# A change to a kernel

A Trainium2 kernel in raw Bass. Each change is traced through the code before it is run; then its result is given, and at the end why.

## The inputs

From the reference program:

~~~python
D_MODEL = 1024
BATCH = 1
SEQ = 512
DEPTH = 2
CHUNK = 64
Q_BLOCK = 128
N_MIXERS = 2
SB_HEADS = 16
SB_HEAD_DIM = D_MODEL // SB_HEADS
DIFF_HEADS = 8
DIFF_HEAD_DIM = D_MODEL // (2 * DIFF_HEADS)
DIFF_V_DIM = 2 * DIFF_HEAD_DIM
ROPE_THETA = 500000.0
ROT_DIM = DIFF_HEAD_DIM // 4
D_FF = -(-8 * D_MODEL // (3 * 256)) * 256
EPS = 1e-6
NEG_INF = -1e30
N_SB = (DEPTH + 1) // 2
N_DIFF = DEPTH // 2
DEPTH_2 = 1
NORM_EPS = 1e-6
POOL_WINDOWS = (2, 4, 8, 16)
POOL_GROUPS = 4
POOL_WIDTH = D_MODEL // 2
POOL_GROUP_DIM = POOL_WIDTH // POOL_GROUPS
ATTN_HEADS = 8
ATTN_HEAD_DIM = 64
ATTN_WIDTH = ATTN_HEADS * ATTN_HEAD_DIM
SSD_HEAD_DIM = 64
SSD_WIDTH = D_MODEL
SSD_HEADS = SSD_WIDTH // SSD_HEAD_DIM
SSD_GROUPS = 2
SSD_STATE = 128
SSD_CONV = 4
SSD_CHUNK = 128
SSD_CONV_CH = SSD_WIDTH + 2 * SSD_GROUPS * SSD_STATE
N_BRANCH = 3
FFN_DIM = 2816
FFN_CONV = 3
IN_TOTAL = sum(IN_SPLITS)
_drawn_inputs = setup_inputs
def setup_inputs(seed=0):
    out = dict(first_inputs(seed))
    for name, value in second_inputs(seed + 1).items():
        if name != "x":
            out[name + "_2"] = value
    return out
def setup_inputs(seed=0):
    import zlib
    import numpy as np
    out = dict(_drawn_inputs(seed))
    spreads = {}
    factors = {'q_norm': 4.804,
     'k_norm': 4.826,
     'lambda_k1': 175.104,
     'lambda_q2': 6.997,
     'lambda_k2': 8.0,
     'sub_norm': 4.884,
     'norm_mix_2': 4.574,
     'ssd_conv_b_2': 6.147,
     'ssd_norm_2': 23.5,
     'norm_ffn_2': 6.045,
     'ffn_conv_b_2': 6.19,
     'norm_final_2': 25.535,
     'lambda_q1': 64.0,
     'ssd_d_2': 64.0,
     'pool_scale_2': 2.715}
    for name, (base, spread) in spreads.items():
        noise = np.random.default_rng([zlib.crc32(name.encode()), seed]).standard_normal(out[name].shape)
        drawn = base * np.exp(spread * noise) if base else spread * noise
        out[name] = jnp.asarray(drawn.astype(out[name].dtype))
    for name, factor in factors.items():
        out[name] = (out[name] * factor).astype(out[name].dtype)
    return out
~~~

## The kernel

This version passes the check below. Parts that the changes do not touch are left out, as marked.

~~~python
import numpy as np
import concourse.bass as bass
from concourse import mybir
from contextlib import ExitStack
P = 128
SEQ = 512
DM = 1024
KT = DM // P
DFF = 2816
FT = DFF // P
NB = SEQ // P
HIDE = -float(2 ** 100)
# ... lines 13 to 18 left out
TABLES = ["ident", "ones", "ones64"]
# ... lines 20 to 23 left out
T_EPS = T_FREQ + 1
# ... lines 25 to 31 left out
X_BC = X_XS + DM
X_DT, X_GATE = 4616, 4632
BC_TILES = (0, 2, 1, 3)
def shape_tables():
    k, q = np.arange(P)[:, None], np.arange(P)[None, :]
    t = {
# ... lines 38 to 46 left out
        "ones64": k // 64 == q // 64,
# ... lines 48 to 66 left out
class At:
    def __init__(self, first, reg=None, step=0):
        self.first, self.reg, self.step = first, reg, step
    def __add__(self, k):
        return At(self.first + k, self.reg, self.step)
    def of(self, times, plus=0):
        k = times * self.first + plus
        return k if self.reg is None else self.reg * (times * self.step) + k
    @property
    def slot(self):
        return self.first % 2
    def half(self):
        return At(self.first // 2, self.reg, self.step // 2)
    def ds(self, size=1):
        return bass.ds(self.of(size), size)
    def ds_from(self, first):
        return bass.ds(self.of(1, first), 1)
    def scale(self, m):
        return At(self.first * m, self.reg, self.step * m)
class Steps:
    def __init__(self, eng, sem, start):
        self.eng, self.sem, self.start, self.n = eng, sem, start, 0
    def did(self, ins):
        ins.then_inc(self.sem, 1)
        self.n += 1
    def settle(self):
        self.eng.wait_ge(self.sem, self.start.of(1, self.n))
# ... lines 94 to 103 left out
def three_blocks(nc, tables, x, positions, attn_norm, w_in, w_out, q_norm, k_norm, lambda_q1, lambda_k1,
# ... lines 105 to 110 left out
    U_QKV, U_WO, U_FF, U_DN = [0, 100], [24, 124], [32, 132, 293], [76, 176, 337]
# ... lines 112 to 119 left out
    with ctx:
        def sem(name):
            return ctx.enter_context(nc.semaphore(name))
# ... lines 123 to 142 left out
        cosT, sinT = fixed("cosT", [P, SEQ]), fixed("sinT", [P, SEQ])
# ... lines 144 to 150 left out
            def new(name, shape, dt=f32):
                t = nc.alloc_sbuf_tensor_at(name, shape, dt, offset=at[0])
                at[0] += 4 * int(np.prod(shape[1:])) + 31 & ~31
                assert at[0] <= nc.sbuf_usable_end, (name, at[0], nc.sbuf_usable_end)
                return t
            return new
        new = place(0)
        x_tok = new("x_tok", [P, NB, DM])
# ... lines 159 to 162 left out
        new = place(0)
        o_hi = new("o_hi", [P, KT, SEQ], f32r)
        o_lo = new("o_lo", [P, KT, SEQ], f32r)
        qb = [new(f"qb{s}", [P, SEQ]) for s in range(2)]
        kb = [new(f"kb{s}", [P, SEQ]) for s in range(2)]
# ... lines 168 to 177 left out
        new = place(mix0)
        q_raw = [new(f"q_raw{j}", [P, SEQ]) for j in range(2)]
        q_sq, q_rs, q_n, q_c = (new(f"q_{k}", [P, SEQ]) for k in ("sq", "rs", "n", "c"))
        cosK, sinK = new("cosK", [P, SEQ]), new("sinK", [P, SEQ])
        prob = [[new(f"prob{s}{m}", [P, SEQ]) for m in range(2)] for s in range(2)]
# ... lines 183 to 188 stand in the diff
        ya_hi, ya_lo = new("ya_hi", [P, 4, SEQ], f32r), new("ya_lo", [P, 4, SEQ], f32r)
        ys_hi, ys_lo = new("ys_hi", [P, KT, SEQ], f32r), new("ys_lo", [P, KT, SEQ], f32r)
        new = place(48 * 1024)
        y_raw = new("y_raw", [P, KT, SEQ])
        new = place(64 * 1024)
        pad = [new(f"pad{s}", [P, 16 + SEQ]) for s in range(3)]
        pdev, pout = new("pdev", [P, SEQ]), new("pout", [P, SEQ])
        new = place(64 * 1024)
# ... lines 197 to 202 left out
        new = place(32 * 1024)
        fprobT = new("fprobT", [P, 2, NB, SEQ])
        new = place(64 * 1024)
# ... lines 206 to 216 left out
        new = place(32 * 1024)
# ... lines 218 to 221 left out
        new = place(91 * 1024)
        fd_z, fd_l = new("fd_z", [48, SEQ]), new("fd_l", [48, SEQ])
        fd_0, fd_c = new("fd_0", [48, SEQ]), new("fd_c", [48, SEQ])
        new = place(103 * 1024)
        grs = [new(f"grs{g}", [P, SEQ]) for g in range(2)]
        new = place(107 * 1024)
        c_fox, c_ssd = new("c_fox", [P, SEQ], f32r), new("c_ssd", [P, SEQ], f32r)
        new = place(109 * 1024)
        w7_hi = [new(f"w7_hi{f}", [P, P], f32r) for f in range(2)]
        w7_lo = [new(f"w7_lo{f}", [P, P], f32r) for f in range(2)]
        new = place(111 * 1024)
        dtT = new("dtT", [P, 2, NB, 16])
        cT = new("cT", [P, NB, 16])
        new = place(64 * 1024)
# ... lines 236 to 238 left out
        new = place(107 * 1024)
        g_sig.append(new("g_sig1", [P, SEQ]))
        m_sum = new("m_sum", [P, SEQ])
        new = place(88 * 1024)
        out_tok = new("out_tok", [P, NB, DM])
        new = place(105 * 1024)
        rs_tok = new("rs_tok", [P, NB])
        new = place(96 * 1024)
        cpad = [new(f"cpad{s}", [P, 2 + SEQ]) for s in range(2)]
        cout = [new(f"cout{s}", [P, SEQ]) for s in range(2)]
        new = place(0)
# ... lines 250 to 256 left out
        S2 = [ctx.enter_context(nc.psum_tensor(f"S{s}", [P, 2, SEQ], f32)) for s in range(2)]
        S = [S2[s // 2][:, s % 2, :] for s in range(4)]
        ob = ctx.enter_context(nc.psum_tensor("ob", [P, SEQ], f32))
        misc = ctx.enter_context(nc.psum_tensor("misc", [P, SEQ], f32))
        second_half = (ob, lin[(V_DN[2] + KT - 2) % 2], lin[(V_DN[2] + KT - 1) % 2], misc)
        def table(name):
            n = TABLES.index(name)
            return tab[:, n * P:(n + 1) * P]
# ... lines 265 to 290 left out
        df_z, df_max, df_p, df_mix = sem("df_z"), sem("df_max"), sem("df_p"), sem("df_mix")
        df_tr, df_copied, df_pv, df_vtr, df_vt = sem("df_tr"), sem("df_copied"), sem("df_pv"), sem("df_vtr"), sem("df_vt")
        df_sq, df_sum, df_rs, df_gain, df_qk = sem("df_sq"), sem("df_sum"), sem("df_rs"), sem("df_gain"), sem("df_qk")
# ... lines 294 to 311 left out
        def out_bank(l, f):
            return {2: (misc, S[0])[l], 3: (S[0], S[1])[l]}.get(f, lin[(V_WO[l] + f) % 2])
# ... lines 314 to 317 left out
        def _(sp):
# ... lines 319 to 322 left out
            def load(u, w, col, kt0=0, kts=KT):
# ... lines 324 to 326 left out
                sp.dma_start(raw[u.slot][:, 0:kts, :], kview(w)[:, kt0:kt0 + kts, bass.ds(col, P)])\
                  .then_inc(raw_in[u.slot], 16)
# ... lines 329 to 350 left out
            load(At(0), w_in[0], 0)
            load(At(1), w_in[0], DM)
# ... lines 353 to 362 left out
            def qkv(layer, pairs, w, u0, cols):
                def one(n, last=None, loaded=0):
                    for j, c in enumerate(cols[loaded:], loaded):
                        load(n.scale(3) + (u0 + j), w, n.of(P, c))
                if u0 == 0:
                    one(At(0), loaded=2)
                    one(At(1))
                by_two(sp, pairs, one, 0 if u0 else 2)
# ... lines 371 to 378 left out
                by_two(sp, FT, one)
            def down(w, u0):
                def one(f, last=None):
                    load(f.scale(3) + u0, w, f.of(P), 0, 8)
                    load(f.scale(3) + (u0 + 1), w, f.of(P), 8, 8)
# ... lines 384 to 390 stand in the diff
            if until == 3:
                w2 = w_in_2[0]
                for g in range(4):
                    load(At(U_POOL + g), w2, P * g)
                u = At(U_FD)
                sp.wait_ge(lo_ready, u.of(1, 1))
                for c, x0, n, s_in in ((0, X_F, 8, fd_in), (32, X_DT, 16, raw_in[u.slot])):
                    sp.dma_start(raw[u.slot][:, :, c:c + n], kview(w2)[:, :, x0:x0 + n]).then_inc(s_in, 16)
                qkv(2, 4, w2, U_FOX, (X_Q, X_Q + 512, X_Q + 1024))
# ... lines 400 to 404 left out
                def merge_tile(f, last=None):
                    for b, (w, kts) in enumerate(((p_pool_2, 4), (p_attn_2, 4), (p_ssd_2, KT))):
                        load(f.scale(6) + (U_MRG + 2 * b), w2, f.of(P, X_GATE + DM * b))
# ... lines 408 to 422 left out
        def _(act):
# ... lines 424 to 426 left out
            def hi(u):
                act.wait_ge(raw_in[u.slot], u.half().of(16, 16))
                act.wait_ge(lin_done, u.of(1, 1))
                act.activation(w_hi[u.slot][:, :, :], raw[u.slot][:, :, :], ACT.Copy).then_inc(hi_ready, 1)
            def squares(v, r):
                act.wait_ge(evac, v.of(1, 1 + CREDIT))
                act.wait_ge(sq_sums, r.of(1, 2))
                act.activation(sq[:, :], xt[r.slot][:, :], ACT.Square).then_inc(sq_ready, 1)
            def token_scale(n, u=None):
# ... lines 436 to 439 left out
                act.activation(rsB[:, :], misc[:, :], ACT.Ln, scale=1.0 / DM, bias=eps_col).then_inc(rs_ready, 1)
                act.wait_ge(rs_ready, 2 * n + 1)
                act.activation(rsB[:, :], rsB[:, :], ACT.Exp, scale=-0.5).then_inc(rs_ready, 1)
            def rotary_and_exps():
                act.wait_ge(prep, PREP_TURN)
                act.activation(sinT[:, :], turn[:, :], ACT.Sin).then_inc(prep_act, 1)
                act.activation(whole[:, :], turn[:, :], ACT.Abs).then_inc(prep_act, 1)
                act.wait_ge(prep_act, 2)
                act.activation(cosT[:, :], whole[:, :], ACT.Sin, scale=-1.0, bias=tab[:, T_HALF_PI:T_HALF_PI + 1])\
# ... lines 449 to 451 left out
                act.activation(lam_sum[:, :], lam_sum[:, :], ACT.Exp).then_inc(prep_act, 1)
                act.activation(cols[32:48, C_A:C_A + 1], cols[32:48, C_A:C_A + 1], ACT.Exp).then_inc(prep_act, 1)
            def stick_breaking(u0):
                def soften(n, g):
# ... lines 456 to 460 left out
                    act.activation(soft_j, soft_j, ACT.Exp, scale=-1.0).then_inc(sb_soft_t, 1)
                    act.wait_ge(sb_soft_t, t.of(3, 2))
                    act.activation(soft_j, soft_j, ACT.Ln, bias=1.0).then_inc(sb_soft_t, 1)
                def weights(n, g):
                    t, j = n.scale(4) + g, NB - 1 - g
                    act.wait_ge(sb_exp_in, t.of(1, 1))
                    act.activation(wgt[:, :, OFF[j]:OFF[j] + SPAN[j]], S2[g % 2][:, :, 0:SPAN[j]], ACT.Exp).then_inc(sb_w, 1)
# ... lines 468 to 491 left out
                by_two(act, KT, pair)
            def differential(u0, v0):
                def exps(n, i):
                    N = P * (i + 1)
# ... lines 496 to 510 stand in the diff
                    act.wait_ge(df_tr, n.of(4, i + 1))
                    act.activation(diffT[:, 0:i + 1, P * i:P * i + P],
                                   misc[:, 0:P * (i + 1)].rearrange("p (j c) -> p j c", c=P), ACT.Copy).then_inc(df_copied, 1)
                def values(n):
                    act.wait_ge(df_vtr, n.of(1, 1))
                    act.activation(vt[n.slot][:, :, :], misc[:, :].rearrange("p (b c) -> p b c", b=NB), ACT.Copy)\
                       .then_inc(df_vt, 1)
                def out_norm(n):
                    act.wait_ge(df_pv, n.of(1, 2))
                    act.activation(o_sq[:, :], ob[:, :], ACT.Square).then_inc(df_osq, 1)
                    act.wait_ge(df_osum, n.of(1, 1))
                    act.activation(o_rs[:, :], S[2][:, :], ACT.Ln, scale=1.0 / P, bias=eps_col).then_inc(df_ors, 1)
                    act.wait_ge(df_ors, n.of(2, 3))
                    act.activation(o_rs[:, :], o_rs[:, :], ACT.Exp, scale=-0.5).then_inc(df_ors, 1)
# ... lines 525 to 551 left out
                        qk_scale(n + 1, 1)
                    out_norm(n)
                    if not last:
                        values(n + 1)
                hi(At(u0 + 2))
# ... lines 557 to 563 stand in the diff
                by_two(act, KT, head)
            def residual_begun(u0, v0, r0):
                def squares_of(f):
                    act.wait_ge(evac, v0 + f + 1 + CREDIT)
                    act.wait_ge(sq_sums, r0 + f + 2)
# ... lines 569 to 596 left out
            def forget_and_dt():
# ... lines 598 to 602 left out
                act.activation(fd_l[:, :], fd_l[:, :], ACT.Exp, scale=-1.0).then_inc(fd_soft, 1)
                act.wait_ge(fd_soft, 2)
                act.activation(fd_l[:, :], fd_l[:, :], ACT.Ln, bias=1.0).then_inc(fd_soft, 1)
                hi(At(U_FOX + 2))
            def decays():
                act.wait_ge(fd_step, FD_SUMS)
                for c in range(NB):
                    act.activation(fd_l[32:48, P * c:P * c + P], fd_c[32:48, P * c:P * c + P], ACT.Exp, scale=-1.0,
                                   bias=fd_c[32:48, P * c + P - 1:P * c + P]).then_inc(fd_dec, 1)
            def forgetting():
                def exps(n, i):
                    N, t = P * (i + 1), 4 * n + i
                    act.wait_ge(fx_max, 2 * t + 2)
                    for a in range(2):
                        act.activation(fprob[i % 2][:, a, 0:N], S2[i % 2][:, a, 0:N], ACT.Exp, bias=fmax[:, i, a:a + 1],
                                       accum_out=fsum[:, i, a:a + 1]).then_inc(fx_p, 1)
# ... lines 619 to 655 left out
            def ssd():
# ... lines 657 to 662 left out
                def group_log(g):
                    act.wait_ge(sd_gs, 4 * g + 4)
                    act.activation(grs[g][:, :], S[3][:, :], ACT.Ln, scale=1.0 / 512, bias=eps_col).then_inc(sd_grs, 1)
                def group_root(g):
                    act.wait_ge(sd_grs, 2 * g + 1)
                    act.activation(grs[g][:, :], grs[g][:, :], ACT.Exp, scale=-0.5).then_inc(sd_grs, 1)
# ... lines 669 to 672 left out
                for n in range(KT):
                    hi(At(U_SSD + 2 * n + 3))
                    for a in range(2):
                        act.wait_ge(sd_dec, 2 * n + a + 1)
                        act.activation(E[a][:, :], S[a][:, :], ACT.Exp).then_inc(sd_E, 1)
                    for a in range(2):
                        for c in range(NB):
                            k = slice(P * c, P * c + P)
                            act.activation(L[a][:, k], S[a][:, k], ACT.Relu, scale=-1.0,
                                           bias=cT[:, c, 2 * n + a:2 * n + a + 1]).then_inc(sd_gap, 1)
                        act.wait_ge(sd_gap, NB * (2 * n + a + 1))
                        act.activation(L[a][:, :], L[a][:, :], ACT.Exp, scale=-1.0).then_inc(sd_L, 1)
# ... lines 685 to 731 left out
            eps_col = tab[:, T_EPS:T_EPS + 1]
# ... lines 733 to 745 left out
            for l in range(min(until, 2)):
                if l == 0:
                    stick_breaking(U_QKV[l])
                else:
                    differential(U_QKV[l], V_QKV[l])
# ... lines 751 to 756 left out
                token_scale(2 * l + 2, None if end else (U_QKV[1], U_POOL)[l])
            if until == 3:
# ... lines 759 to 773 left out
                act.activation(rs_tok[:, :], misc[:, 0:16 * NB:16], ACT.Ln, scale=1.0 / DM, bias=eps_col).then_inc(rs_ready, 1)
                act.wait_ge(rs_ready, 13)
                act.activation(rs_tok[:, :], rs_tok[:, :], ACT.Exp, scale=-0.5).then_inc(rs_ready, 1)
                act.wait_ge(rs_ready, 14)
                for b in range(NB):
                    act.wait_ge(fin_tr, b + 1)
                    act.activation(out_tok[:, b, 0:SEQ], S[b][:, :], ACT.Copy, scale=rs_tok[:, b:b + 1]).then_inc(fin_first, 1)
        @block.vector
        def _(dve):
# ... lines 783 to 791 left out
            def split(u):
                dve.wait_ge(hi_ready, u.of(1, 1))
                dve.tensor_tensor(w_lo[u.slot][:, :, :], raw[u.slot][:, :, :], w_hi[u.slot][:, :, :].bitcast(f32),
# ... lines 795 to 799 left out
            def residual_tile(v, u, f, r, gain, last):
                dve.wait_ge(sq_ready, r.of(1, 1))
                leave(v, u)
                residual_sum(lin[v.slot], f, r)
                residual_rest(v, f, r, gain, last)
            def residual_sum(acc, f, r):
                dve.tensor_tensor(xt[r.slot][:, :], acc[:, :], xT[:, f.ds(), :], ALU.add).then_inc(evac, 1)
            def residual_rest(v, f, r, gain, last):
                x_f = xT[:, f.ds(), :]
                g = vec[:, f.ds_from(gain)]
                s = Steps(dve, resid, r.scale(3))
                dve.wait_ge(evac, v.of(1, LIN0))
                s.did(dve.tensor_scalar(x_f, xt[r.slot][:, :], 1.0, None, ALU.mult))
                s.did(dve.tensor_scalar(h_hi[:, f.ds(), :], xt[r.slot][:, :], g, None, ALU.mult))
                s.settle()
                s.did(dve.scalar_tensor_tensor(h_lo[:, f.ds(), :], xt[r.slot][:, :], g, h_hi[:, f.ds(), :].bitcast(f32),
                                               ALU.mult, ALU.subtract))
                if not last:
                    dve.wait_ge(sq_ready, r.of(1, 1 + CREDIT))
                    dve.wait_ge(sq_sums, r.of(1, 2))
                    dve.tensor_tensor(sq_sum[:, :], sq_sum[:, :], sq[:, :], ALU.add).then_inc(sq_sums, 1)
# ... lines 821 to 835 left out
            def residual_begun(l, gain):
# ... lines 837 to 840 left out
                def take(f):
# ... lines 842 to 845 left out
                    dve.tensor_tensor(xT[:, f, :], out_bank(l, f)[:, :], xT[:, f, :], ALU.add).then_inc(evac, 1)
                def rest(f):
# ... lines 848 to 854 left out
                    if f < KT - 1:
                        dve.wait_ge(sq_ready, r + 1 + CREDIT)
                        dve.wait_ge(sq_sums, r + 2)
                        dve.tensor_tensor(sq_sum[:, :], sq_sum[:, :], sq[:, :], ALU.add).then_inc(sq_sums, 1)
# ... lines 859 to 875 left out
            def stick_breaking(u0, v0):
                def qkv_tile(n, j):
                    v = n.scale(3) + (v0 + j)
                    leave(v, n.scale(3) + (u0 + j))
                    dst = (qb[n.slot], kb[n.slot], vf)[j]
                    dve.scalar_tensor_tensor(dst[:, :], lin[v.slot][:, :], 0.125 if j == 0 else 1.0, rsB[:, :],
                                             ALU.mult, ALU.mult).then_inc(evac, 1)
                def values(n):
                    dve.wait_ge(sb_vtr, n.of(1, 1))
                    dve.tensor_copy(vt[n.slot][:, :, :], misc[:, :].rearrange("p (b c) -> p b c", b=NB))\
                       .then_inc(sb_vt, 1)
                def softplus(n, g):
                    j = NB - 1 - g
                    N, blk = SPAN[j], slice(OFF[j], OFF[j] + SPAN[j])
                    s = Steps(dve, sb_soft, n.scale(SB_SOFT[NB]) + SB_SOFT[g])
                    dve.wait_ge(sb_soft_t, (n.scale(4) + g).of(3, 3))
                    s.did(dve.scalar_tensor_tensor(soft[:, :, blk], S2[g % 2][:, :, 0:N], 0.0, soft_t[:, :, blk], ALU.max, ALU.add))
                    s.settle()
                    if g:
                        later = slice(OFF[j] + P, OFF[j] + N)
                        s.did(dve.tensor_tensor(soft[:, :, later], soft[:, :, later],
                                                soft[:, :, OFF[j + 1]:OFF[j + 1] + SPAN[j + 1]], ALU.add))
# ... lines 898 to 901 left out
                def output(n):
                    s = Steps(dve, sb_o, n.scale(2) + 1)
                    dve.wait_ge(sb_pv, n.of(1, 1))
                    s.did(dve.tensor_scalar(o_hi[:, n.ds(), :], ob[:, :], 1.0, None, ALU.mult))
                    s.settle()
                    s.did(dve.tensor_tensor(o_lo[:, n.ds(), :], ob[:, :], o_hi[:, n.ds(), :].bitcast(f32), ALU.subtract))
# ... lines 908 to 936 left out
                dve.tensor_copy(vec[:, 16:R_ALL], ob[:, 16:R_ALL]).then_inc(vec_ready, 1)
# ... lines 938 to 943 left out
                by_two(dve, KT, pair)
            def differential(u0, v0):
                def maxima(n, i):
                    s = Steps(dve, df_max, n.scale(12) + 3 * i)
                    dve.wait_ge(df_z, n.of(4, i + 1))
# ... lines 949 to 955 stand in the diff
                    dve.wait_ge(df_p, n.of(8, 2 * i + 2))
                    s.did(dve.reciprocal(dinv[:, c, :], dsum[:, c, :]))
                    s.settle()
                    s.did(dve.tensor_scalar(dinv[:, c, 1:2], dinv[:, c, 1:2], cols[:, C_NLAM:C_NLAM + 1], None, ALU.mult))
                    s.settle()
                    s.did(dve.tensor_scalar(prob[c][1][:, 0:N], prob[c][1][:, 0:N], dinv[:, c, 1:2], None, ALU.mult))
                    s.settle()
                    s.did(dve.scalar_tensor_tensor(diff[c][:, 0:N], prob[c][0][:, 0:N], dinv[:, c, 0:1], prob[c][1][:, 0:N],
                                                   ALU.mult, ALU.add))
                def qkv_tile(n, j):
                    v = n.scale(3) + (v0 + j)
                    leave(v, n.scale(3) + (u0 + j))
# ... lines 968 to 990 stand in the diff
                    s.did(dve.scalar_tensor_tensor(o_n[:, :], ob[:, :], cols[:, C_SUB:C_SUB + 1], o_rs[:, :], ALU.mult, ALU.mult))
                    s.settle()
                    s.did(dve.tensor_scalar(o_hi[:, n.ds(), :], o_n[:, :], 1.0, None, ALU.mult))
                    s.settle()
                    s.did(dve.tensor_tensor(o_lo[:, n.ds(), :], o_n[:, :], o_hi[:, n.ds(), :].bitcast(f32), ALU.subtract))
                def head(n, last):
# ... lines 997 to 1012 left out
                    if last:
                        keep_row(1, 1)
                    split(At(U_WO[1] + 2) if last else u + 2)
                    mix(n, 3)
# ... lines 1017 to 1028 stand in the diff
                for dst, c in ((cosK, C_KG), (sinK, C_KS), (cosT, C_QG), (sinT, C_QS)):
                    turned.did(dve.tensor_scalar(dst[:, :], (cosT, sinT)[c in (C_KS, C_QS)][:, :], cols[:, c:c + 1], None, ALU.mult))
                    if c == C_KS:
                        turned.settle()
                qkv_tile(At(0), 0)
                turned.settle()
                split(At(u0 + 2))
# ... lines 1036 to 1047 stand in the diff
                    s = Steps(dve, ff_step, f.scale(3) + 3 * FT * layer)
                    v, u = f.scale(2) + v0, f.scale(2) + u0
                    leave(v, u)
                    dve.tensor_tensor(gate[:, :], lin[v.slot][:, :], rsB[:, :], ALU.mult).then_inc(evac, 1)
                    split(u + 2)
                    leave(v + 1, u + 1)
                    dve.tensor_tensor(up[:, :], lin[(v + 1).slot][:, :], rsB[:, :], ALU.mult).then_inc(evac, 1)
# ... lines 1055 to 1063 left out
            def pooling():
# ... lines 1065 to 1067 left out
                steps = Steps(dve, pl_step, At(0))
                def mixed(g):
                    dve.wait_ge(pl_mix, g + 1)
                    steps.settle()
                    steps.did(dve.tensor_scalar(pout[:, :], ob[:, :], vec[:, R_PSCALE + g:R_PSCALE + g + 1], None, ALU.mult))
# ... lines 1073 to 1076 left out
                for g, w in enumerate(POOL_WINDOWS):
# ... lines 1078 to 1080 left out
                    dve.tensor_tensor(pad[0][:, 16:], lin[v.slot][:, :], rsB[:, :], ALU.mult).then_inc(evac, 1)
                    dve.wait_ge(evac, v.of(1, LIN0))
                    src, k = 0, 1
                    while k < w:
                        dst = 1 if src != 1 else 2
                        steps.did(dve.tensor_tensor(pad[dst][:, 16:], pad[src][:, 16:], pad[src][:, 16 - k:16 + SEQ - k], ALU.add))
# ... lines 1087 to 1097 left out
            def fox_tile(n, j):
# ... lines 1099 to 1101 left out
                dve.scalar_tensor_tensor(dst[:, :], lin[v.slot][:, :], 0.125 if j == 0 else 1.0, rsB[:, :],
                                         ALU.mult, ALU.mult).then_inc(evac, 1)
            fd_steps = Steps(dve, fd_step, At(0))
            def forget_and_dt(last_mix):
# ... lines 1106 to 1111 left out
                dve.tensor_tensor(fd_z[:, :], lin[v.slot][0:48, :], rsB[0:48, :], ALU.mult).then_inc(evac, 1)
                dve.wait_ge(evac, v.of(1, LIN0))
                for r in (slice(0, 8), slice(32, 48)):
                    s.did(dve.tensor_scalar(fd_z[r, :], fd_z[r, :], cols[r, C_FDB:C_FDB + 1], None, ALU.add))
# ... lines 1116 to 1123 left out
                s.did(dve.tensor_tensor_scan(fd_c[0:8, :], fd_l[0:8, :], fd_0[0:8, :], 0.0, ALU.add, ALU.add))
# ... lines 1125 to 1130 left out
            def dt_sums():
                s, r = fd_steps, slice(32, 48)
                s.did(dve.scalar_tensor_tensor(fd_z[r, :], fd_z[r, :], 0.0, fd_l[r, :], ALU.max, ALU.add))
# ... lines 1134 to 1136 left out
                for c in range(NB):
                    k = slice(P * c, P * c + P)
                    s.did(dve.tensor_tensor_scan(fd_c[r, k], fd_l[r, k], fd_0[r, k], 0.0, ALU.add, ALU.add))
# ... lines 1140 to 1197 left out
            def fox_output(n):
                dve.wait_ge(fx_pv, n + 1)
                dve.tensor_copy(ya_hi[:, n, :], ob[:, :]).then_inc(fx_o, 1)
                dve.wait_ge(fx_o, 2 * n + 1)
                dve.tensor_tensor(ya_lo[:, n, :], ob[:, :], ya_hi[:, n, :].bitcast(f32), ALU.subtract).then_inc(fx_o, 1)
            def causal_conv(t, v, u, done):
                leave(v, u)
                s = Steps(dve, cv_step, At(4 * done))
# ... lines 1206 to 1208 left out
                dve.tensor_tensor(convB[:, 3:], lin[v.slot][:, :], rsB[:, :], ALU.mult).then_inc(evac, 1)
                dve.wait_ge(evac, v.of(1, LIN0))
                w = [vec[:, R_SCW + 12 * k + t:R_SCW + 12 * k + t + 1] for k in range(4)]
                s.did(dve.tensor_scalar(conv[:, :], convB[:, 3:], w[3], vec[:, R_SCB + t:R_SCB + t + 1], ALU.mult, ALU.add))
                for k in range(3):
                    s.settle()
                    s.did(dve.scalar_tensor_tensor(conv[:, :], convB[:, k:k + SEQ], w[k], conv[:, :], ALU.mult, ALU.add))
            def bc_tiles():
# ... lines 1217 to 1224 left out
                for g in range(2):
# ... lines 1226 to 1232 left out
                    dve.tensor_tensor(CB[g][:, :].rearrange("p (c l) -> p c l", c=NB),
                                      S[0][:, :].rearrange("p (c l) -> p c l", c=NB),
# ... lines 1235 to 1238 left out
            def ssd():
                def x_tile(n):
                    causal_conv(n, At(V_SSD + 2 * n), At(U_SSD + 2 * n), 4 + n)
                def z_tile(n):
# ... lines 1243 to 1245 left out
                    dve.tensor_tensor(z_raw[:, :], lin[v.slot][:, :], rsB[:, :], ALU.mult).then_inc(evac, 1)
# ... lines 1247 to 1253 left out
                def states(n):
                    s = Steps(dve, sd_h, At(5 * n))
                    dve.wait_ge(sd_st, n + 1)
                    s.did(dve.tensor_copy(state[:, 0, :], S[2][:, 0:P]))
                    for c in (1, 2):
                        s.settle()
                        for a in range(2):
                            k = slice(64 * a, 64 * a + 64)
                            s.did(dve.scalar_tensor_tensor(state[:, c, k], state[:, c - 1, k], E[a][:, P * c + P - 1:P * c + P],
                                                           S[2][:, P * c + 64 * a:P * c + 64 * a + 64], ALU.mult, ALU.add))
# ... lines 1264 to 1311 left out
            def merge():
                def begin():
# ... lines 1314 to 1328 left out
                    def gate_of(b):
                        v = v0 + 2 * b
                        leave(v, u0 + 2 * b)
                        dve.tensor_tensor(g_raw[b % 2][:, :], lin[v.slot][:, :], rsB[:, :], ALU.mult).then_inc(evac, 1)
# ... lines 1333 to 1360 left out
                def one(f, last):
                    s = Steps(dve, mg_step, f.scale(4) + 1)
                    v0, u0 = f.scale(6) + V_MRG, f.scale(6) + U_MRG
                    for b in range(3):
                        v = v0 + 2 * b
                        leave(v, u0 + 2 * b)
                        dve.tensor_tensor(g_raw[b % 2][:, :], lin[v.slot][:, :], rsB[:, :], ALU.mult).then_inc(evac, 1)
# ... lines 1368 to 1373 left out
                        dve.tensor_tensor(dst[:, :], lin[(v + 1).slot][:, :], g_sig[b % 2][:, :], ALU.mult).then_inc(evac, 1)
# ... lines 1375 to 1385 left out
            def conv_swiglu(u0, v0):
# ... lines 1387 to 1389 left out
                def one(f, last):
                    for j in range(2):
# ... lines 1392 to 1394 left out
                        dve.tensor_tensor(cpad[j][:, 2:], lin[v.slot][:, :], rsB[:, :], ALU.mult).then_inc(evac, 1)
# ... lines 1396 to 1411 left out
            def last_residual():
                dve.wait_ge(ss_done, R_DN[2] // KT - 1)
                dve.memset(sq_sum[:, :], 0.0).then_inc(sq_sums, 1)
                for f in range(KT):
# ... lines 1416 to 1421 left out
                    dve.tensor_tensor(xt[r.slot][:, :], lin[v.slot][:, :], xT[:, f, :], ALU.add).then_inc(evac, 1)
# ... lines 1423 to 1425 left out
                    if f < KT - 1:
                        dve.wait_ge(sq_ready, r.of(1, 1 + CREDIT))
                        dve.wait_ge(sq_sums, r.of(1, 2))
                        dve.tensor_tensor(sq_sum[:, :], sq_sum[:, :], sq[:, :], ALU.add).then_inc(sq_sums, 1)
# ... lines 1430 to 1486 left out
            for f in range(KT):
                dve.wait_ge(x_tr, f + 1)
                dve.tensor_copy(xT[:, f, :], S[f % 4][:, :]).then_inc(x_kept, 1)
                if f == 0:
                    dve.wait_ge(vec_tr, 1)
                    dve.tensor_copy(vec[:, 0:16], ob[:, 0:16]).then_inc(vec_ready, 1)
# ... lines 1493 to 1495 left out
            for l in range(min(until, 2)):
                if l:
                    dve.wait_ge(rs_ready, 4 * l + 2)
                (stick_breaking, differential)[l](U_QKV[l], V_QKV[l])
# ... lines 1500 to 1517 left out
        def _(pe):
            pe.sem_inc(lin_done, CREDIT)
            pe.sem_inc(df_pv, 1)
            def product(u, v, hi, lo, k0=0, kts=KT, first=True, last=True, parts=(0, 1, 2), ks=None, late=None, free=None):
                acc, wh, wl = lin[v.slot][:, :], w_hi[u.slot], w_lo[u.slot]
# ... lines 1523 to 1537 left out
            def sum_squares(r0):
                pe.wait_ge(sq_sums, r0 + KT + 1)
                pe.matmul(misc[:, :], table("ones"), sq_sum[:, :], start=True, stop=False)
                pe.wait_ge(sq_ready, r0 + KT + CREDIT)
                pe.matmul(misc[:, :], table("ones"), sq[:, :], start=False, stop=True).then_inc(ss_done, 1)
            def begin_out(l, f, parts, rows=range(KT - 1)):
                u, acc = At(U_WO[l] + f), out_bank(l, f)
                wh, wl = w_hi[u.slot], w_lo[u.slot]
# ... lines 1546 to 1580 left out
            def stick_breaking(u0, v0, late):
                def scores(n, g):
# ... lines 1583 to 1585 left out
                    for a in range(2):
                        k = slice(64 * a, 64 * a + 64)
                        pe.matmul(S2[g % 2][:, a, 0:SPAN[j]], kb[n.slot][k, P * j:P * j + P], qb[n.slot][k, P * j:SEQ],
# ... lines 1589 to 1607 left out
                def weigh(n, g):
# ... lines 1609 to 1613 left out
                    for a in range(2):
                        cols = slice(64 * a, 64 * a + 64)
                        ins = pe.matmul(ob[cols, P * j:SEQ], vt[n.slot][:, j, cols], wgt[:, a, OFF[j]:OFF[j] + SPAN[j]],
# ... lines 1617 to 1619 left out
                def turn_values(n):
                    pe.wait_ge(evac, n.of(3, v0 + 3 + CREDIT))
                    pe.wait_ge(sb_vt, n.of(1))
                    for b in range(NB):
                        ins = pe.transpose(misc[:, b * P:(b + 1) * P], vf[:, b * P:(b + 1) * P], table("ident"))
# ... lines 1625 to 1683 left out
            def differential(u0, v0, late):
                def scores(n, i):
                    N = P * (i + 1)
                    if i >= 2:
                        pe.wait_ge(df_p, n.of(8, 2 * (i - 1)))
                    for m in range(2):
                        rows_, dst = slice(64 * m, 64 * m + 64), S[2 * (i % 2) + m]
                        pe.matmul(dst[:, 0:N], qb[n.slot][rows_, P * i:P * i + P], kb[n.slot][rows_, 0:N], start=True, stop=True)
                    for m in range(2):
                        rows_ = slice(64 * m, 64 * m + 64)
                        ins = pe.matmul(S[2 * (i % 2) + m][:, N - 64:N], mask("hide_diff")[rows_, :],
# ... lines 1695 to 1697 left out
                def turn_diff(n, i):
                    pe.wait_ge(df_mix, n.of(16, 4 * i + 4))
                    if i:
                        pe.wait_ge(df_copied, n.of(4, i))
                    for j in range(i + 1):
                        ins = pe.transpose(misc[:, P * j:P * j + P], diff[i % 2][:, P * j:P * j + P], table("ident"))
                    ins.then_inc(df_tr, 1)
                def qk_sum(n, j, ahead=True):
# ... lines 1706 to 1712 stand in the diff
                        pe.wait_ge(df_rs, n.of(4, 5))
                    pe.wait_ge(df_vt, n.of(1, 1))
                    for j in range(NB):
                        ins = pe.matmul(ob[:, P * j:SEQ], vt[n.slot][:, j, :], diffT[:, j, P * j:SEQ], start=j == 0, stop=j == NB - 1)
                    ins.then_inc(df_pv, 1)
                def turn_values(n, v_at):
                    pe.wait_ge(evac, v_at)
                    for b in range(NB):
                        ins = pe.transpose(misc[:, b * P:(b + 1) * P], vf[:, b * P:(b + 1) * P], table("ident"))
                    ins.then_inc(df_vtr, 1)
                def out_sum(n):
                    pe.wait_ge(df_osq, n.of(1, 1))
                    pe.wait_ge(df_p, n.of(8, 8))
                    pe.matmul(S[2][:, :], table("ones"), o_sq[:, :], start=True, stop=True).then_inc(df_osum, 1)
# ... lines 1727 to 1733 stand in the diff
                    if not last:
                        linear(n + 1, 0)
                    else:
                        pe.wait_ge(df_o, n.of(3))
                        begin_out(1, 0, (0, 1, 2), range(KT - 2))
# ... lines 1739 to 1754 left out
                    if last:
                        pe.wait_ge(df_p, n.of(8, 6))
# ... lines 1757 to 1805 left out
            def pooling(late):
                def mix(g):
                    pe.wait_ge(pl_step, pooled(g))
                    pe.matmul(ob[:, :], pmix[:, g, :], pdev[:, :], start=True, stop=True).then_inc(pl_mix, 1)
# ... lines 1810 to 1817 left out
            def forgetting(last_mix):
                def linear(n, j, parts=(0, 1, 2)):
                    product(At(U_FOX + 3 * n + j), At(V_FOX + 3 * n + j), h_hi, h_lo, parts=parts)
                def turn_values(n):
# ... lines 1822 to 1824 left out
                    for b in range(NB):
                        ins = pe.transpose(misc[:, b * P:(b + 1) * P], fv[:, b * P:(b + 1) * P], table("ident"))
# ... lines 1827 to 1842 left out
                def turn(n, i):
                    pe.wait_ge(fx_n, 3 * (4 * n + i) + 3)
                    for a in range(2):
                        for j in range(i + 1):
                            ins = pe.transpose(S2[i % 2][:, a, P * j:P * j + P], fprob[i % 2][:, a, P * j:P * j + P], table("ident"))
                    ins.then_inc(fx_tr, 1)
                def weigh(n):
# ... lines 1850 to 1853 left out
                    for j in range(NB):
                        for a in range(2):
                            k = slice(64 * a, 64 * a + 64)
                            ins = pe.matmul(ob[k, P * j:SEQ], fvt[n % 2][:, j, k], fprobT[:, a, j, P * j:SEQ], start=j == 0,
# ... lines 1858 to 1863 left out
                def turn_decays():
                    pe.wait_ge(fd_step, FD_ALL)
                    for k, src in enumerate((fd_z, fd_l, fd_c)):
                        for c in range(NB):
                            ins = pe.transpose(misc[:, 64 * k + 16 * c:64 * k + 16 * c + 16], src[32:48, P * c:P * c + P],
                                               table("ident")[32:48, 32:48])
# ... lines 1870 to 1896 left out
            def bc_tiles():
                def group(g):
                    pe.wait_ge(cv_silu, 2 * g + 2)
                    pe.wait_ge(bc_kept, 2 * g)
                    for b in range(NB):
                        ins = pe.transpose(misc[:, b * P:(b + 1) * P], Bf[:, b * P:(b + 1) * P], table("ident"))
                    ins.then_inc(bc_tr, 1)
                    for c in range(NB):
                        k = slice(P * c, P * c + P)
                        ins = pe.matmul(S[0][:, k], Bf[:, k], CT[g][:, k], start=True, stop=True)
# ... lines 1907 to 1912 left out
            def group_sum(n):
# ... lines 1914 to 1916 left out
                pe.matmul(S[3][:, :], table("ones"), y_sq[:, :], start=n % 4 == 0, stop=n % 4 == 3).then_inc(sd_gs, 1)
            def ssd():
                def turn_x(n):
                    pe.wait_ge(cv_silu, 4 + n + 1)
                    for b in range(NB):
                        ins = pe.transpose(misc[:, b * P:(b + 1) * P], xs[n % 2][:, b * P:(b + 1) * P], table("ident"))
# ... lines 1923 to 1925 left out
                for n in range(KT):
                    g = n // 4
                    for a in range(2):
                        r, e = slice(64 * a, 64 * a + 64), 2 * n + a
                        pick = table_r("pick")[r, e:e + 1]
                        pe.matmul(S[a][:, :], pick.to_broadcast([64, P]), c_ssd[r, :], start=True, stop=True).then_inc(sd_dec, 1)
                    product(At(U_SSD + 2 * n + 2), At(V_SSD + 2 * n + 2), h_hi, h_lo, parts=(0,))
                    pe.wait_ge(sd_xd, 2 * n + 2)
                    for c in range(3):
                        ins = pe.matmul(S[2][:, P * c:P * c + P], Bt[g][:, c, :], xdd[n % 2][:, c, :], start=True, stop=True)
# ... lines 1936 to 1948 left out
                    for c in range(NB):
                        t = slice(P * c, P * c + P)
                        for a in range(2):
                            k = slice(64 * a, 64 * a + 64)
                            ins = pe.matmul(ob[k, t], xd[n % 2][:, c, k], L[a][:, t], start=True, stop=c == 0)
# ... lines 1954 to 2000 left out
            def x_squares(f):
                pe.wait_ge(sq_ready, f + 1 + CREDIT)
                pe.matmul(misc[:, :], table("ones"), (sq, sq_sum)[f % 2][:, :], start=f == 0, stop=f == KT - 1).then_inc(x_sq, 1)
            pe.wait_ge(tab_in, 32)
            pe.transpose(ob[:, 0:16], rows[0][0:16, :], table("ident")[0:16, 0:16]).then_inc(vec_tr, 1)
# ... lines 2006 to 2015 left out
            def turn_vectors():
                pe.wait_ge(rows_in, 16 * ROWS_IN)
                pe.wait_ge(vec_ready, 1)
                for n, m in enumerate((P, P, 51)):
                    pe.transpose(ob[:, n * P:n * P + m], rows[n][0:m, :], table("ident")[0:m, 0:m]).then_inc(vec_tr, 1)
# ... lines 2021 to 2084 left out
~~~

## The check

Each version is built for the chip and then run in the instruction-level simulator with its race detector on. The run must end, and the outputs must be finite and agree with the reference within bounds. A version can fail by a data race, a semaphore race, a deadlock, NaN or inf, wrong values, a read of memory that it has not written, or a refusal by the build. The simulator fills memory that was never written with NaN and refuses most reads of bytes that still belong to an earlier tile.

## Change 1, to the kernel above

~~~diff
--- before.py
+++ after.py
@@ -183,6 +183,7 @@
         diff = [new(f"diff{s}", [P, SEQ]) for s in range(2)]
         diffT = new("diffT", [P, NB, SEQ])
         dmax, dsum, dinv = (new(f"d{k}", [P, 2, 2]) for k in ("max", "sum", "inv"))
+        q_inv = [new(f"q_inv{s}", [P, NB, 2]) for s in range(2)]
         o_sq, o_rs, o_n = (new(f"o_{k}", [P, SEQ]) for k in ("sq", "rs", "n"))
         new = place(0)
         yp_hi, yp_lo = new("yp_hi", [P, 4, SEQ], f32r), new("yp_lo", [P, 4, SEQ], f32r)
@@ -384,7 +385,7 @@
                     load(f.scale(3) + (u0 + 2), w, f.of(P), 16, 6)
                 by_two(sp, KT, one)
             for l in range(min(until, 2)):
-                qkv(l, KT, w_in[l], U_QKV[l], (0, DM, 2 * DM))
+                qkv(l, KT, w_in[l], U_QKV[l], ((0, DM, 2 * DM), (DM, 0, 2 * DM))[l])
                 tiles(KT, w_out[l], U_WO[l])
                 gate_up(w_gate[l], 0, w_up[l], 0, U_FF[l])
                 down(w_down[l], U_DN[l])
@@ -496,15 +497,17 @@
                     act.wait_ge(df_max, n.of(12, 3 * i + 3))
                     for m in range(2):
                         act.activation(prob[i % 2][m][:, 0:N], S[2 * (i % 2) + m][:, 0:N], ACT.Exp,
-                                       bias=dmax[:, i % 2, m:m + 1], accum_out=dsum[:, i % 2, m:m + 1]).then_inc(df_p, 1)
+                                       bias=dmax[:, i % 2, m:m + 1], scale=q_inv[n.slot][:, i, m:m + 1], accum_out=dsum[:, i % 2, m:m + 1]).then_inc(df_p, 1)
                 def qk_square(n, j):
                     act.wait_ge(evac, n.of(3, v0 + j + 1 + CREDIT))
                     act.activation(q_sq[:, :], q_raw[j][:, :], ACT.Square).then_inc(df_sq, 1)
                 def qk_scale(n, j):
+                    rs = q_inv[n.slot][:, :, :] if j else q_rs[:, :]
+                    sums = S[0][:, 0:2 * NB].rearrange("p (b m) -> p b m", m=2) if j else ob[:, :]
                     act.wait_ge(df_sum, n.of(2, j + 1))
-                    act.activation(q_rs[:, :], (ob, S[0])[j][:, :], ACT.Ln, scale=1.0 / 64, bias=eps_col).then_inc(df_rs, 1)
+                    act.activation(rs, sums, ACT.Ln, scale=1.0 / 64, bias=eps_col).then_inc(df_rs, 1)
                     act.wait_ge(df_rs, n.of(4, 2 * j + 1))
-                    act.activation(q_rs[:, :], q_rs[:, :], ACT.Exp, scale=-0.5).then_inc(df_rs, 1)
+                    act.activation(rs, rs, ACT.Exp, scale=-0.5).then_inc(df_rs, 1)
                 def keep_turned(n, i):
                     if i == 0:
                         act.wait_ge(df_pv, n.of(1, 1))
@@ -557,7 +560,6 @@
                 qk_square(At(0), 0)
                 qk_scale(At(0), 0)
                 qk_square(At(0), 1)
-                act.wait_ge(df_qk, 5)
                 qk_scale(At(0), 1)
                 hi(At(u0 + 3))
                 values(At(0))
@@ -949,7 +951,10 @@
                     for m in range(2):
                         s.did(dve.tensor_reduce(dmax[:, i % 2, m:m + 1], S[2 * (i % 2) + m][:, 0:P * (i + 1)], AX.X, ALU.max))
                     s.settle()
-                    s.did(dve.tensor_scalar(dmax[:, i % 2, :], dmax[:, i % 2, :], -1.0, None, ALU.mult))
+                    if i == 0:
+                        dve.wait_ge(df_rs, n.of(4, 4))
+                    s.did(dve.scalar_tensor_tensor(dmax[:, i % 2, :], dmax[:, i % 2, :], -1.0, q_inv[n.slot][:, i, :], ALU.mult,
+                                                   ALU.mult))
                 def mix(n, i):
                     N, c = P * (i + 1), i % 2
                     s = Steps(dve, df_mix, n.scale(16) + 4 * i)
@@ -968,23 +973,23 @@
                     dst = (q_raw[0], q_raw[1], vf)[j]
                     dve.tensor_tensor(dst[:, :], lin[v.slot][:, :], rsB[:, :], ALU.mult).then_inc(evac, 1)
                 def qk_parts(n, j, begun=True):
-                    s = Steps(dve, df_qk, n.scale(10) + 5 * j)
+                    s = Steps(dve, df_qk, n.scale(9) + 5 * j)
                     dve.wait_ge(evac, (n.scale(3) + (v0 + j)).of(1, LIN0))
                     if begun:
                         s.settle()
-                    s.did(dve.tensor_tensor(q_n[:, :], q_raw[j][:, :], (cosT, cosK)[j][:, :], ALU.mult))
+                    s.did(dve.tensor_tensor(q_n[:, :], q_raw[j][:, :], (cosK, cosT)[j][:, :], ALU.mult))
                     s.did(dve.stream_shuffle(q_c[:, :], q_raw[j][:, :], SWAP))
                 def qk_turn(n, j):
-                    s = Steps(dve, df_qk, n.scale(10) + (5 * j + 2))
-                    s.settle()
-                    s.did(dve.tensor_tensor(q_c[:, :], q_c[:, :], (sinT, sinK)[j][:, :], ALU.mult))
-                    s.settle()
-                    s.did(dve.tensor_tensor(q_n[:, :], q_n[:, :], q_c[:, :], ALU.add))
-                def qk_scaled(n, j):
-                    s = Steps(dve, df_qk, n.scale(10) + (5 * j + 4))
-                    s.settle()
-                    dve.wait_ge(df_rs, n.of(4, 2 * j + 2))
-                    s.did(dve.tensor_tensor((qb, kb)[j][n.slot][:, :], q_n[:, :], q_rs[:, :], ALU.mult))
+                    s = Steps(dve, df_qk, n.scale(9) + (5 * j + 2))
+                    s.settle()
+                    s.did(dve.tensor_tensor(q_c[:, :], q_c[:, :], (sinK, sinT)[j][:, :], ALU.mult))
+                    s.settle()
+                    s.did(dve.tensor_tensor((q_n, qb[n.slot])[j][:, :], q_n[:, :], q_c[:, :], ALU.add))
+                def key_scaled(n):
+                    s = Steps(dve, df_qk, n.scale(9) + 4)
+                    s.settle()
+                    dve.wait_ge(df_rs, n.of(4, 2))
+                    s.did(dve.tensor_tensor(kb[n.slot][:, :], q_n[:, :], q_rs[:, :], ALU.mult))
                 def output(n):
                     s = Steps(dve, df_o, n.scale(3) + 3)
                     dve.wait_ge(df_ors, n.of(2, 4))
@@ -1017,12 +1022,11 @@
                     if last:
                         split(At(U_WO[1] + 3))
                     if not last:
-                        qk_scaled(n + 1, 0)
+                        key_scaled(n + 1)
                         qkv_tile(n + 1, 1)
                         qk_parts(n + 1, 1)
                         qk_turn(n + 1, 1)
                         split(u + 3)
-                        qk_scaled(n + 1, 1)
                         qkv_tile(n + 1, 2)
                     output(n)
                 turned = Steps(dve, df_gain, At(0))
@@ -1036,12 +1040,11 @@
                 qk_parts(At(0), 0, False)
                 qk_turn(At(0), 0)
                 qkv_tile(At(0), 1)
-                qk_scaled(At(0), 0)
+                key_scaled(At(0))
                 qk_parts(At(0), 1)
                 qk_turn(At(0), 1)
                 qkv_tile(At(0), 2)
                 split(At(u0 + 3))
-                qk_scaled(At(0), 1)
                 by_two(dve, KT, head)
             def swiglu(layer, u0, v0):
                 def one(f, last):
@@ -1706,7 +1709,13 @@
                     pe.wait_ge(df_sq, n.of(2, j + 1))
                     if j and ahead:
                         pe.wait_ge(df_p, n.of(8, -2))
-                    pe.matmul((ob, S[0])[j][:, :], table("ones64"), q_sq[:, :], start=True, stop=True).then_inc(df_sum, 1)
+                    if j == 0:
+                        pe.matmul(ob[:, :], table("ones64"), q_sq[:, :], start=True, stop=True).then_inc(df_sum, 1)
+                        return
+                    for b in range(NB):
+                        ins = pe.matmul(S[0][:, 2 * b:2 * b + 2], q_sq[:, P * b:P * b + P], table("ones64")[:, 0:P:64], start=True,
+                                        stop=True)
+                    ins.then_inc(df_sum, 1)
                 def weigh(n, last):
                     pe.wait_ge(df_copied, n.of(4, 4))
                     if not last:
@@ -1727,7 +1736,8 @@
                 def linear(n, j, parts=(0, 1, 2), late=None):
                     product(n.scale(3) + (u0 + j), n.scale(3) + (v0 + j), h_hi, h_lo, parts=parts, late=late)
                 def head(n, last):
-                    pe.wait_ge(df_qk, n.of(10, 10))
+                    pe.wait_ge(df_qk, n.of(9, 9))
+                    pe.wait_ge(df_rs, n.of(4, 3))
                     scores(n, 0)
                     pe.wait_ge(df_ors, n.of(2, 1))
                     scores(n, 1)
~~~

### Trace

1. Hunks in order.
 - Arena: `q_inv` is added, two tensors [P, 4, 2], 32 bytes each. `o_sq`, `o_rs` and `o_n` move up by 64 bytes.
 - Sync: layer 1 loads its columns in the order (DM, 0, 2*DM), so tile 0 is the key and tile 1 the query.
 - ACT: `exps` gains `scale=q_inv[...]`. `qk_scale` with j=1 reads 8 columns of S[0] and writes `q_inv`. The prologue wait `df_qk, 5` goes.
 - DVE: `maxima` gains a wait on `df_rs` and multiplies by `q_inv`. `df_qk` counts 9 per head. The tables are swapped, the query turn writes `qb`, `key_scaled` replaces `qk_scaled(.,0)`, and `qk_scaled(.,1)` goes from prologue and head.
 - PE: `qk_sum` with j=1 becomes four [128, 2] matmuls. `head` waits `df_qk` 9n+9 and `df_rs` 4n+3.

2. Loads. Could layer 1 still receive preloaded columns in the old order? The early loads at(0) and at(1) use `w_in[0]`, and `loaded=2` applies only under `if u0 == 0`; layer 1 has u0 = 100. The layer index picks (DM, 0, 2*DM) for l=1. `q_raw[0]` then holds the key, multiplied by `(cosK, cosT)[0]` and `(sinK, sinT)[0]`, and the query takes cosT and sinT. All four tables are finished by `turned.settle()` before the first `qk_parts`. Names and contents agree.

3. Algebra. `scores` puts queries on partitions: the stationary operand is `qb[...][rows_, P*i:P*i+P]`, half m on rows 64m. A deferred query norm is therefore a per-partition scalar for block i and half m, which is `q_inv[:, i, m:m+1]`. Rotation and gain are linear, so a token's scale commutes with them. Does the sum land there? `q_sq[:, P*b:P*b+P]` is stationary (K = 128 dims, M = 128 tokens). Columns 0 and 64 of `ones64` are ones on rows 0-63 and rows 64-127. Output columns 2b and 2b+1 hold the sums of halves 0 and 1 of block b, and the rearrange "(b m)" reads them in that order. Ln with 1/64 and eps, then Exp at -0.5, gives 1/rms.

4. Softmax. `dmax` becomes (max · -1) · q_inv, and Exp computes q_inv·s - q_inv·max. As q_inv is positive, the maximum stays the maximum and the exponent is at most about 0. A hidden score near -2^100 times an inverse rms (at most 1000 with eps 1e-6) is about -1e33 at worst, finite in fp32, and Exp gives 0. The value is the same up to rounding.

5. `df_qk` count, head 0: key parts 1, 2; turn 3, 4; `key_scaled` starts at 4 and makes 5; query parts start at 5 and make 6, 7; turn starts at 7 and makes 8, 9. Head 1 starts at 9; head 7 ends at 72, and PE waits 9·7+9 = 72. Every `settle` equals the count of everything before it. Could an unseen wait still count by 10? Lines 525 to 550 and 1739 to 1754 are left out; no printed line does so.

6. Removed `act.wait_ge(df_qk, 5)`. It kept `qk_scale(0, 1)` from overwriting `q_rs` while DVE read it. Now that call writes `q_inv[0]`, which nobody has yet read. The next write of `q_rs` is the key of head 1, within head 0. By then `key_scaled(0)` precedes the DVE `qkv_tile(At(0), 2)` and the `maxima(0, ·)` whose own settles follow `df_qk` settle 5 in `qk_parts(At(0), 1)`. For later heads, `key_scaled(n+1)` is settled by `qk_parts(n+1, 1)` before `maxima(n+1, 0)`, on whose `df_max` ACT waits.

7. Removed `qk_scaled(.,1)` carried the wait `df_rs` 4n+4. Who leaned on it? First, PE `scores(n, 0)` overwriting S[0] after Ln read it: the new `df_rs, n.of(4, 3)` is exactly that Ln (key Ln, Exp = 4n+1, 4n+2; query Ln = 4n+3). Second, DVE rewriting `q_raw[1]` for head n+1 after ACT squared it: `maxima(n, 0)` waits 4n+4 before that. Both uses are replaced.

8. `q_inv` readers. DVE `maxima(n, 0)` waits 4n+4, the final Exp, and i = 1..3 follow on the same engine. ACT reads what ACT wrote, which needs completion: `exps` waits `df_max` 12n+3, an increment of the `scalar_tensor_tensor` behind that wait, so the chain holds. Overwrite: `qk_scale(n+2, 1)` reuses the slot during head n+1. `exps(n, ·)` waited for `maxima(n, ·)`, and DVE's `mix(n, ·)` waited on `df_p` for those `exps` before `maxima(n+1, 0)`, on whose `df_max` ACT waits in head n+1. `by_two` unrolls by pairs, so `n.slot` is fixed.

9. S[0] in `qk_sum(n+1, 1)`: `df_p, n.of(8, -2)` evaluated at n+1 is 8n+6, which is `exps(n, 2)` done, the last reader of S[0] and S[1] in head n. Four starts in one bank: does a later start damage earlier columns? The Trainium skill's PSUM page says `first_mm` clears written bits over the 2 KiB bank but not data, and each of these is a complete product with no later accumulation. All 8 columns read have been written. The increment sits on the last matmul, and matmuls complete in program order.

10. `qb` and `kb`. `qk_turn(n+1, 1)` writes `qb[(n+1)%2]`, last read by `scores(n-1, 3)`; DVE consumed that `df_z` in `maxima(n-1, 3)`. `kb` moves earlier within the same head, still after that point. Both slots are written before `df_qk` 9n+9. `q_n` is rewritten by the query parts only after settle 9n+5.

11. `q_sq`: `qk_square` of the next tile follows a `qk_scale` that waited `df_sum`, hence all four matmuls. `ob` keeps `df_rs, n.of(4, 5)`, the Ln of the next key.

12. Cycles. PE `qk_sum(n, 1)` is issued in head n-1 and ACT's query scale follows it there. The new waits in head n look back to those, and the old path implied both. Nothing new closes a circle.

13. Legality. `scale` and `bias` are [P, 1] fp32 SBUF operands, as ACTIVATE permits. DVE's inputs `dmax` and `q_inv` both start at partition 0 in SBUF. The matmul writes 2 fp32 columns of one bank, with a moving step of 64 elements. Space grows by 64 bytes; mix0 is not shown, and the region needs about 42 KiB.

14. Weighing. No printed line shows a fault. The riskiest new access is ACT and DVE reading `q_inv`, closed by `dve.wait_ge(df_rs, n.of(4, 4))`; the S[0] reuse is closed by `pe.wait_ge(df_rs, n.of(4, 3))`. What remains is an unseen wait counting by 10. The forecast is a pass.

Verdict before the run: it passes the check (chance of passing: 88 in 100).

### Result

The version passed the check. It also gave the right result on a Trainium2 chip.

## Why change 1 passed

A near version failed with a data race:

~~~text
PsumBankConflict: PSUM bank conflict (core 0): PE WRITE(S0) and the earlier Activation READ(S0) both use PSUM bank 2, partitions 0-31, and nothing orders them: the earlier instruction is Activation instruction #301 and engine PE is only synchronized with Activation instructions through #300.
Prior Instruction I-1572 : ACT Activation wait:S[df_sum]>=2 out=[dt.float32@q_inv0_115_set:[[8, 128], [1, 8]]] in=[dt.float32@S0_set:[[1024, 128], [1, 8]], dt.float32@tab_58_set+449:[[452, 128], [1, 1]], 0.015625, 0] func=ActivationFunctionType.Ln  update:S[df_rs]++1
[cut]
~~~

From that version to this one:

~~~diff
--- before.py
+++ after.py
@@ -1738,4 +1738,5 @@
                 def head(n, last):
                     pe.wait_ge(df_qk, n.of(9, 9))
+                    pe.wait_ge(df_rs, n.of(4, 3))
                     scores(n, 0)
                     pe.wait_ge(df_ors, n.of(2, 1))
~~~

The easiest place to break was PSUM bank S[0]. The query sums land there, ACT's Ln reads them, and `scores(n, 0)` then overwrites the same bank.

In the old code `qk_scaled(n, 1)` waited for `df_rs` 4n+4 and made the tenth `df_qk` count, so PE's `df_qk` wait also covered that Ln. Now `qk_turn(n, 1)` writes `qb` directly and makes count 9n+9. The only `df_rs` wait behind those counts is `key_scaled`'s 4n+2, the key's Exp. The query Ln is 4n+3, and `pe.wait_ge(df_rs, n.of(4, 3))` supplies exactly that.

The near version lacks this line. Its message names a PE write of S0 against the Activation Ln with `wait:S[df_sum]>=2` that writes `q_inv0`, in bank 2. PE is synchronized with ACT through #300 and the Ln is #301. The PE write is likely the first matmul of `scores(0, 0)`, and #300 is likely the query Square that PE knows through `df_sq`.

The message gives the ordering rule. The Trainium skill's PSUM page says such an overlap in one bank and quadrant raises `PSUM_COLLISION` on the chip. The near version on a chip: not run. The later reads of `q_inv` are ordered by other waits: DVE's on `df_rs` 4n+4 and ACT's on `df_max`.

The trace in hindsight. The forecast was right. Step 7 decided it: it asked what the removed `qk_scaled(.,1)` had protected, named `scores(n, 0)` overwriting S[0] after the Ln, and counted that Ln as 4n+3. The near version's message confirms that very hazard. 

Steps 6, 7, 8, 11 and 12 rested partly on left-out bodies of the ACT, DVE and PE `head` functions and of `by_two`. Step 5's doubt, an unseen wait still counting `df_qk` by 10, is not borne out by the pass. The same run finds no fault in the legality and space points of step 13. The chip gave the right result for this version in its own run.

To carry over. When a deferred scale removes a consumer's wait, list every PSUM bank and buffer whose reuse that wait ordered through a later count, and check that the new counts, or a new wait, still cover the last read.
